# A change to a kernel

A Trainium2 kernel in raw Bass. Each change is traced through the code before it is run; then its result is given, and at the end why.

## The inputs

From the reference program:

~~~python
D_MODEL = 1024
BATCH = 1
SEQ = 1024
DEPTH = 1
DEC_BATCH = 1
DEC_SEQ = 1024
PAST_LEN = 128
MIX_W = D_MODEL
POOL_W = MIX_W // 2
N_POOL = 4
POOL_GROUP = POOL_W // N_POOL
POOL_WINDOWS = (2, 4, 8, 16)
HEAD_DIM = 64
N_HEADS = (MIX_W - POOL_W) // HEAD_DIM
N_KV = 2
GROUP = N_HEADS // N_KV
Q_W = N_HEADS * HEAD_DIM
KV_W = N_KV * HEAD_DIM
IN_W = POOL_W + Q_W + 2 * KV_W
AX_DIM = HEAD_DIM // 2
ROPE_THETA = 10000.0
GRID_W = 64
Q_BLOCK = 128
D_FF = ((8 * D_MODEL // 3 + 255) // 256) * 256
PLE_DIM = 256
EPS = 1e-6
kernel_name = "hybrid_pool_gqa_axial_encoder"
_drawn_inputs = setup_inputs
def setup_inputs(seed: int = 0) -> dict:
    key = jax.random.key(seed)
    ks = jax.random.split(key, 24)
    f32 = jnp.float32
    def nrm(k, shape, scale):
        return jax.random.normal(k, shape, f32) * scale
    def gain(k, shape):
        return 1.0 + 0.05 * jax.random.normal(k, shape, f32)
    return {
        "x_prompt": nrm(ks[0], (BATCH, SEQ, D_MODEL), 1.0),
        "x_sample": nrm(ks[1], (DEC_BATCH, DEC_SEQ, D_MODEL), 1.0),
        "p_prompt": nrm(ks[2], (DEPTH, BATCH, SEQ, PLE_DIM), 1.0),
        "p_sample": nrm(ks[3], (DEPTH, DEC_BATCH, DEC_SEQ, PLE_DIM), 1.0),
        "ln_mix_pre": gain(ks[4], (DEPTH, D_MODEL)),
        "ln_mix_post": gain(ks[5], (DEPTH, D_MODEL)),
        "w_in": nrm(ks[6], (DEPTH, D_MODEL, IN_W), D_MODEL ** -0.5),
        "pool_w": nrm(ks[7], (DEPTH, N_POOL, POOL_GROUP, POOL_GROUP), POOL_GROUP ** -0.5),
        "pool_scale": gain(ks[8], (DEPTH, POOL_W)),
        "q_norm": gain(ks[9], (DEPTH, HEAD_DIM)),
        "k_norm": gain(ks[10], (DEPTH, HEAD_DIM)),
        "w_out": nrm(ks[11], (DEPTH, MIX_W, D_MODEL), MIX_W ** -0.5),
        "ln_ffn_pre": gain(ks[12], (DEPTH, D_MODEL)),
        "ln_ffn_post": gain(ks[13], (DEPTH, D_MODEL)),
        "w_gate": nrm(ks[14], (DEPTH, D_MODEL, D_FF), D_MODEL ** -0.5),
        "w_up": nrm(ks[15], (DEPTH, D_MODEL, D_FF), D_MODEL ** -0.5),
        "w_down": nrm(ks[16], (DEPTH, D_FF, D_MODEL), D_FF ** -0.5),
        "w_ple_proj": nrm(ks[17], (DEPTH, PLE_DIM, D_MODEL), PLE_DIM ** -0.5),
        "w_ple_gate": nrm(ks[18], (DEPTH, D_MODEL, D_MODEL), D_MODEL ** -0.5),
        "b_ple_gate": nrm(ks[19], (DEPTH, D_MODEL), 0.02),
    }
def setup_inputs(seed=0):
    import zlib
    import numpy as np
    out = dict(_drawn_inputs(seed))
    spreads = {}
    factors = {'q_norm': 8.0, 'k_norm': 8.0, 'b_ple_gate': 29.053}
    for name, (base, spread) in spreads.items():
        noise = np.random.default_rng([zlib.crc32(name.encode()), seed]).standard_normal(out[name].shape)
        drawn = base * np.exp(spread * noise) if base else spread * noise
        out[name] = __import__('jax').numpy.asarray(drawn.astype(out[name].dtype))
    for name, factor in factors.items():
        out[name] = (out[name] * factor).astype(out[name].dtype)
    return out
~~~

## The kernel

This version passes the check below. Parts that the changes do not touch are left out, as marked.

~~~python
from contextlib import ExitStack, contextmanager
import numpy as np
import concourse.bass as bass
from concourse import mybir
F32 = mybir.dt.float32
F32R = mybir.dt.float32r
BF16 = mybir.dt.bfloat16
ALU = mybir.AluOpType
ACT = mybir.ActivationFunctionType
AX = mybir.AxisListType
P = 128
D = 1024
SEQ = 1024
NSEQ = 2
KT = D // P
NT = SEQ // P
POOL_W = 512
NPOOL = 4
WINDOWS = (2, 4, 8, 16)
PAD = 8
HD = 64
NH = 8
# ... lines 23 to 26 left out
IN_W = POOL_W + Q_W + 2 * KV_W
# ... lines 28 to 30 left out
PLE = 256
EPS = 1e-6
CH = 512
NCH = NSEQ * SEQ // CH
PARTS = (8, 8, 6)
PART0 = (0, 8, 16)
NHID = DFF // P
GU = tuple(n // 2 for n in PARTS)
DN = 2
# ... lines 40 to 45 left out
    def by(self, ins, n=1):
# ... lines 47 to 62 left out
def misc_schedule():
# ... lines 64 to 72 left out
    order += [("o", 2 * NH - 2), ("o", 2 * NH - 1)]
    return {k: n for n, k in enumerate(order)}
MISC = misc_schedule()
# ... lines 76 to 84 stand in the diff
    x1t_d = nc.dram_tensor("x1_turned", (NCH, P, KT, CH), F32, kind="Internal").ap()
    h2t_d = nc.dram_tensor("h2_turned", (NCH, P, KT, CH), F32, kind="Internal").ap()
    top = ExitStack()
    with top:
        def sem(name):
            return top.enter_context(nc.semaphore(name))
        def sb(stack, name, shape, dt=F32):
            return stack.enter_context(nc.sbuf_tensor(name, shape, dt))
        ps = top.enter_context(nc.psum_tensor("ps", [P, 8, 512], F32))
# ... lines 94 to 103 left out
        waited = {e: sem(f"waited_{n}") for n, e in enumerate(
            (nc.sync, nc.gpsimd, nc.tensor, nc.scalar, nc.vector))}
        def alone(e):
            e.sem_inc(waited[e], 1)
# ... lines 108 to 121 left out
        raw = sb(one, "raw", [P, 2, IN_W])
        heads = sb(one, "heads", [P, NT, NH, HD])
# ... lines 124 to 147 left out
        wout_a = sb(s_w, "wout_a", [P, 2, KT // 2, D], F32R)
# ... lines 149 to 151 left out
        qh = sb(s_c, "qh", [P, 2, 4, 2, HD])
# ... lines 153 to 160 left out
        wout_b = sb(s_d, "wout_b", [P, 2, KT // 2, D], F32R)
        ct = sb(s_d, "ct", [P, 2, 2, KT, P], F32R)
# ... lines 163 to 168 left out
        gpost = sb(s_d, "gpost", [P, D])
        gffn = sb(s_d, "gffn", [P, D])
        s_d.close()
        s_w.close()
        one.close()
# ... lines 174 to 182 stand in the diff
        yrow = sb(two, "yrow", [P, 4, 256])
        gated = sb(two, "gated", [P, 2, CH])
        prod = sb(two, "prod", [P, 2, CH])
        xres = sb(two, "xres", [P, 2, 2, CH])
        sumsq = sb(two, "sumsq", [P, CH])
# ... lines 188 to 193 stand in the diff
            "strip_in7", "strip_hi", "strip_split", "xa_in0", "xa_in1", "x_sum", "x_root", "k_sums", "k_root", "q_sums", "q_root", "h_ready",
            "x_turned", "ht_hi", "ht_split", "kv_done", "u_done", "q_done", "v_hi", "k_raw",
            "v_split", "u_out", "q_out", "u_turned", "u_stored", "k_stack", "k_turned", "k_stored",
            "q_rope", "step_v", "step_a", "step_g", "pw_raw", "pw_hi",
            "score_done", "max_done", "exp_done", "p_turned", "p_hi", "p_split", "pv_done",
            "o_out", "misc_done", "misc_free", "qh_ready", "o_parts", "o_added", "m_ready",
            "xd_in0", "xd_in1", "gains_in", "a_turned", "c_hi", "c_split", "mix_c0", "mix_done",
# ... lines 201 to 207 stand in the diff
        DS = lambda i, n=1: bass.ds(i, n)
        def strip_place(k):
            if k < 2 or k >= KT:
                return raw[:, k % 2, 0:(IN_W if k < KT else D)], f"raw_in{k % 2}"
            if k < KT - 3:
                return early[:, k - 2, :], f"strip_in{k}"
            at = (k - KT + 3) * IN_W
# ... lines 215 to 221 left out
        def _(sp):
            def const(dst, src):
                sp.dma_start(dst, src).then_inc(consts_in, 16)
            def rows_in(n, slot):
                sp.dma_start(xs_a[:, slot, :], x[DS(n), :, :].rearrange("t p d -> p (t d)"))\
                    .then_inc(S[f"xa_in{slot}"], 16)
            def strip(k):
# ... lines 229 to 234 stand in the diff
                sp.dma_start(gin[:], g_mix_pre.rearrange("(k p) -> p k", p=P)).then_inc(S["first_in"], 16)
                sp.dma_start(qtok[:].rearrange("p h d -> p (h d)").rearrange("p (g n) -> p g n", g=NPOOL),
# ... lines 237 to 248 left out
            with sp.Fori(0, NSEQ) as g:
# ... lines 250 to 252 left out
                with sp.Fori(0, NT // 2 - 1) as i:
                    for j in range(2):
                        t = 2 * i + 2 + j
                        sp.wait_ge(S["h_ready"], g * NT + t - 1)
                        rows_in(g * NT + t, j)
                stage_end(sp)
                for k in range(KT, KT + 6):
# ... lines 260 to 273 stand in the diff
                    sp.wait_ge(S["strip_split"], g * 16 + 2 * KT - 1 + k)
                    strip(k)
                def store(t, c, o):
                    n = g * NT + t
                    sp.wait_ge(S["x1_out"], n + 1)
                    sp.dma_start(x1t_d[DS(c), :, :, o:o + P].rearrange("c p k n -> p (c k) n"),
                                 x1t[:]).then_inc(S["x1_stored"], 16)
                    sp.wait_ge(S["h2_out"], n + 1)
                    sp.dma_start(h2t_d[DS(c), :, :, o:o + P].rearrange("c p k n -> p (c k) n"),
                                 h2t[:]).then_inc(S["h2_stored"], 16)
                for t in range(NT):
                    store(t, 2 * g + t // 4, (t % 4) * P)
                    if t + 2 < NT:
                        sp.wait_ge(S["x1_ready"], g * NT + t + 1)
                        sp.dma_start(xs_d[:, t % 2, :], x[DS(g * NT + t + 2), :, :].rearrange("t p d -> p (t d)"))\
                            .then_inc(S[f"xd_in{t % 2}"], 16)
# ... lines 290 to 310 stand in the diff
            def down(b, part):
                half = PARTS[part] // 2
                with sp.Fori(0, DN) as i:
                    load(b + i, 0, cols(w_down, PART0[part], half, i * 512, 512))
                    load(b + i, 1, cols(w_down, PART0[part] + half, half, i * 512, 512))
            def ple(b):
                with sp.Fori(0, NPLE) as i:
# ... lines 318 to 324 stand in the diff
                    b = b + NPLE
                down(b, 0)
                b = b + DN
# ... lines 328 to 336 left out
        def _(pool):
            step = Signal(S["step_g"])
            def go(ins):
                step.by(ins)
                pool.wait_ge(step.sem, step.value)
                alone(pool)
            nc.gpsimd.memset(chan[:], 0.0).then_inc(S["pads_set"], 1)
            with repeat(pool, NSEQ, {step: POOL_STEPS}) as g:
                stages[pool] = (g, 0)
                stage_end(pool)
                def windows(job):
# ... lines 348 to 351 left out
                    lo, hi = 8, 520
                    reach = []
                    for lev in range(grp, -1, -1):
                        reach.insert(0, (lo, hi))
                        d = 2 ** lev // 2 if lev else 0
                        lo, hi = lo - d, hi + d
# ... lines 358 to 370 left out
                    at = 8 if hf == 0 else 512
# ... lines 372 to 376 left out
                    if job >= 1:
                        pool.wait_ge(S["misc_done"], g * NMISC + MISC[("pool", job - 1)] + 1)
                        alone(pool)
                    go(nc.gpsimd.tensor_copy(mt_hl[:, 0, :], m[:, 8:520]))
                    nc.gpsimd.tensor_tensor(mt_hl[:, 1, :], m[:, 8:520], mt_hl[:, 0, :].bitcast(F32),
                                            ALU.subtract).then_inc(S["m_ready"], 1)
                def add_parts(hc):
                    h, half = hc // 2, hc % 2
                    pool.wait_ge(S["misc_free"], g * NMISC + MISC[("o", hc)] + 1)
# ... lines 386 to 400 stand in the diff
                            q_split(h + 1, half)
                    if h:
                        add_parts(2 * h - 2)
                    windows(h)
                    if h:
                        add_parts(2 * h - 1)
# ... lines 407 to 412 stand in the diff
                    pool.dma_start(x2[:, 0, 2 * j:2 * j + 2].bitcast(F32),
                                   h2t_d[DS(c), :, 2 * j:2 * j + 2, :].rearrange("c p k n -> p (c k) n"))\
                        .then_inc(S[f"h2_in{j}"], 16)
            def load_p(c):
                pool.wait_ge(S["pp_turned"], c)
                pool.dma_start(ptok[:], p[DS(c * 4, 4)].rearrange("t p n -> p t n")).then_inc(S["p_in"], 16)
# ... lines 419 to 424 left out
            def store_y(c):
                with pool.Fori(0, NPLE) as i:
                    pool.wait_ge(S["y_out"], c * NPLE + i + 1)
                    pool.dma_start(y[DS(c * 4, 4), :, DS(i * 256, 256)].rearrange("t p n -> p t n"),
                                   yrow[:]).then_inc(S["y_stored"], 16)
            def embedding(c):
# ... lines 431 to 439 stand in the diff
                embedding(c)
                pool.wait_ge(S["doneA"], 2 * (BODIES0 + c * BODIES + GU[0] + NPLE))
                pool.wait_ge(S["h2_split"], 4 * (c + 2))
# ... lines 443 to 445 left out
            pool.wait_ge(S["y_stored"], 16 * NCH * NPLE)
# ... lines 447 to 449 left out
        def _(pe):
            def mm(out, lhs, rhs, start, stop):
                return nc.tensor.matmul(out, lhs, rhs, start=start, stop=stop)
# ... lines 453 to 455 left out
            pe.sem_inc(S["q_done"], 2)
            with pe.Fori(0, NSEQ) as g:
# ... lines 458 to 471 left out
                def first_columns():
                    for k in range(KT):
                        pe.wait_ge(S["strip_split"], g * 16 + k + 1)
                        for out, at, n in ((ps[:, 4, 0:2 * KV_W], POOL_W + Q_W, 2 * KV_W),
# ... lines 476 to 479 left out
                            if k == KT - 1:
                                last.then_inc(S["u_done" if at == 0 else "kv_done"], 1)
# ... lines 482 to 518 left out
                def misc(key):
                    pe.wait_ge(S["misc_free"], g * NMISC + MISC[key])
                def turn_q(h, half):
                    misc(("q", h, half))
                    pe.wait_ge(S["qh_ready"], (g * NH + h) * 2 + half + 1)
                    for t in range(4):
                        last = turn(ps[:, 7, t * P:(t + 1) * P], qh[:, half, t].rearrange("p a d -> p (a d)"))
                    last.then_inc(S["misc_done"], 1)
                def scores(s):
# ... lines 528 to 535 stand in the diff
                            last = mm(ps[:, b + c, :], qs[:, h % 2, u * P:(u + 1) * P],
                                      keys[:, h // GROUP, a, c * 512:(c + 1) * 512], a == 0, a == 1)
                    last.then_inc(S["score_done"], 1)
# ... lines 539 to 547 left out
                def pv(hc, j):
                    h, b = hc // 2, hc % 2
                    pe.wait_ge(S["p_split"], 2 * (g * NSTEP + 4 * hc + 3) + j // 2 + 1)
                    if j == 0 and hc >= 1:
                        pe.wait_ge(S["o_out"], g * 2 * NH + hc)
# ... lines 553 to 558 left out
                def turn_o(hc):
                    misc(("o", hc))
                    pe.wait_ge(S["o_out"], g * 2 * NH + hc + 1)
                    for t in range(4):
                        last = turn(ps[:, 7, t * P:(t + 1) * P], ot[:, t * P:(t + 1) * P])
                    last.then_inc(S["misc_done"], 1)
                def pooled(job):
                    misc(("pool", job))
                    pe.wait_ge(S["m_ready"], g * NH + job + 1)
                    for m, (a, b) in enumerate(((0, 0), (0, 1), (1, 0))):
                        last = mm(ps[:, 7, :], poolw[:, a, job // 2, :], mt_hl[:, b, :], m == 0, m == 2)
                    last.then_inc(S["misc_done"], 1)
# ... lines 571 to 593 left out
                def turn_a(t):
                    n = g * NT + t
                    pe.wait_ge(S["c_split"], n)
                    rows = heads[:, t].rearrange("p h d -> p (h d)")
# ... lines 598 to 618 stand in the diff
                        pe.wait_ge(S["x1_ready"], n + 1)
                        pe.wait_ge(S["h2_out"], n)
                    else:
                        pe.wait_ge(S["h2_ready"], n + 1)
                        pe.wait_ge(S["x1_out"], n + 1)
                    src = (x1, h2)[which]
                    for k in range(KT):
# ... lines 626 to 640 stand in the diff
                stage_end(pe)
            def side(b, sd):
                pe.wait_ge(S["split" + "AB"[sd]], b + 1)
                pe.wait_ge(S[("low_free", "high_free")[sd]], 2 * b)
            def gate_up(b, times, rows=None):
                with pe.Fori(0, times) as i:
                    for sd in range(2):
                        side(b + i, sd)
                        w = wb[:, sd].rearrange("p e (k n) -> p e k n", k=KT)
                        for j in range(2):
                            for k in range(KT):
                                if rows is not None and sd == 0 and j == 0:
                                    pe.wait_ge(S["h2_split"], 4 * rows + k // 2 + 1)
                                for m, (a, e) in enumerate(((0, 0), (0, 1), (1, 0))):
                                    last = mm(ps[:, 2 * sd + j, :], w[:, a, k, j * P:(j + 1) * P],
                                              h2c[:, e, k, :], k == 0 and m == 0, k == KT - 1 and m == 2)
                            last.then_inc(S["done" + "AB"[sd]], 1)
            def down(b, part, tiles, between=None):
                half = PARTS[part] // 2
                for i in range(DN):
                    for sd in range(2):
# ... lines 662 to 666 left out
                        for j in range(4):
                            if sd == 0 and j == 2:
                                pe.wait_ge(S["high_free"], 2 * (b + i))
                            for k in range(half):
                                if i == 0 and j == 0:
                                    pe.wait_ge(S["ff_split"], tiles + sd * half + k + 1)
# ... lines 673 to 677 left out
                            if j % 2:
                                last.then_inc(S["done" + "AB"[sd]], 1)
                    if i == 0 and between:
                        between()
            def token_sums(c):
                pe.wait_ge(S["sum_split"], c + 1)
# ... lines 684 to 701 left out
            def ple(b, c):
                for i in range(NPLE):
                    for sd in range(2):
# ... lines 705 to 707 left out
                        kts = (KT, PLE // P)[sd]
# ... lines 709 to 743 left out
        def _(act):
            copy = lambda out, src, **k: nc.scalar.activation(out, src, ACT.Copy, **k)
# ... lines 746 to 752 left out
            with act.Fori(0, NSEQ) as g:
                stages[act] = (g, 0)
                def strip(k):
                    src, landed = strip_place(k)
                    act.wait_ge(S[landed], strips_landed(g, k))
                    if k < KT:
                        ins = copy(win[:, 0, k, :], src, scale=gin[:, k:k + 1])
                    elif k < KT + 4:
                        ins = copy(wout_a[:, 0, k - KT, :], src)
                    else:
                        ins = copy(wout_b[:, 0, k - KT - 4, :], src)
                    ins.then_inc(S["strip_hi"], 1)
# ... lines 765 to 871 left out
                def post_a(t):
                    n = g * NT + t
                    act.wait_ge(S["mix_done"], 2 * (n + 1))
# ... lines 875 to 885 left out
                def x1_out(t):
# ... lines 887 to 889 left out
                    copy(x1t[:].rearrange("p k n -> p (k n)"), pair(5)).then_inc(S["x1_out"], 1)
                def h2_out(t):
                    n = g * NT + t
                    act.wait_ge(S["h2_turned"], n + 1)
                    act.wait_ge(S["h2_stored"], n * 16)
                    copy(h2t[:].rearrange("p k n -> p (k n)"), pair(5)).then_inc(S["h2_out"], 1)
# ... lines 896 to 909 left out
                h2_out(NT - 2)
                post_b(NT - 1)
# ... lines 912 to 927 stand in the diff
                    act.wait_ge(S["high_free"], 2 * b)
                    nc.scalar.activation(gated[:, j, :], ps[:, j, :], ACT.Silu).then_inc(S["low_free"], 1)
                weights(b + 1, 0)
                for j in range(2):
                    act.wait_ge(S["high_free"], 2 * b + j + 1)
                    copy(ff[:, 0, DS(tile + j), :].rearrange("p k n -> p (k n)"), prod[:, j, :])\
                        .then_inc(S["ff_hi"], 1)
                weights(b + 1, 1)
# ... lines 936 to 938 left out
            def y_rows(c, i):
                act.wait_ge(S["y_turned"], c * NPLE + i + 1)
                act.wait_ge(S["y_stored"], 16 * (c * NPLE + i))
                copy(yrow[:].rearrange("p t n -> p (t n)"), pair(4)).then_inc(S["y_out"], 1)
# ... lines 943 to 946 left out
            def last_down(b, c, ahead):
                for i in range(DN):
# ... lines 949 to 952 left out
                            split_h2(c + 1, j)
                    for q, out in enumerate((gated, prod)):
# ... lines 955 to 961 stand in the diff
                def body(b, i):
                    weights(b, 0)
                    if part == 0:
                        for q in range(2):
                            act.wait_ge(S["doneB"], 2 * (b - 1) + q + 1)
                            copy(ft[:, DS(4 * i + 2 * q, 2), :].rearrange("p k n -> p (k n)"), pair(2 * q))\
                                .then_inc(S[("low_free", "high_free")[q]], 2)
# ... lines 969 to 976 left out
            def x2_pairs(c, i):
                for q in range(2):
                    n = 2 * i + q
                    act.wait_ge(S["x2_ready"], c * 4 + n + 3)
                    copy(x2[:, 0, DS(2 * n, 2), :].rearrange("p k n -> p (k n)"),
                         ft[:, DS(2 * n, 2), :].rearrange("p k n -> p (k n)")).then_inc(S["x2_hi"], 1)
            def embedded_rows(c):
                act.wait_ge(S["sum_done"], c + 1)
                root(rnorm[:], ps[:, 6, :], D).then_inc(S["sum_root"], 1)
                act.wait_ge(S["pp_turned"], c + 1)
                copy(pturn[:, 0].rearrange("p k n -> p (k n)"), pair(4)).then_inc(S["pp_hi"], 1)
            def ple_body(b, c, i, last=False):
                if not last:
                    weights(b + 1, 0)
                for j in range(2):
                    act.wait_ge(S["doneA"], 2 * b + j + 1)
                    act.wait_ge(S["high_free"], 2 * b)
                    nc.scalar.activation(gated[:, j, :], ps[:, j, :], ACT.Sigmoid,
                                         bias=bgate[:, DS(2 * i + j)]).then_inc(S["low_free"], 1)
# ... lines 996 to 1006 left out
            def chunk(b, c, before, ahead=True):
# ... lines 1008 to 1025 left out
                gate_ups(b, GU[2])
                last_down(b + GU[2], c, ahead)
            weights(0, 0)
# ... lines 1029 to 1034 stand in the diff
            chunk(BODIES0 + (NCH - 2) * BODIES, NCH - 1, NCH - 2, False)
            embedded_rows(NCH - 1)
            with act.Fori(0, 2) as i:
# ... lines 1038 to 1041 left out
        def _(dve):
            step = Signal(S["step_v"])
            V = nc.vector
            def go(ins):
                step.by(ins)
                dve.wait_ge(step.sem, step.value)
# ... lines 1048 to 1051 left out
            V.memset(eps[:, 1:2], HD * EPS).then_inc(S["eps_set"], 1)
# ... lines 1053 to 1056 left out
            def head_sums(src, h, done):
                a = tmp_a[:, 0:h, :]
                go(V.tensor_tensor(a, src, src, ALU.mult))
                V.tensor_reduce(small[:, 6:6 + h], a, AX.X, ALU.add).then_inc(done, 1)
            def head_norm_rope(src, h, gain, t, out, rooted, n):
# ... lines 1062 to 1066 left out
                two = lambda ap: ap.rearrange("p h (d e) -> p h d e", e=2)
# ... lines 1068 to 1072 left out
            with repeat(dve, NSEQ, {step: V_STEPS}) as g:
                stages[dve] = (g, 0)
                def strip(k):
                    dve.wait_ge(S["strip_hi"], g * 16 + k + 1)
                    if k < KT:
                        V.scalar_tensor_tensor(out=win[:, 1, k, :], in0=strip_place(k)[0],
                                               scalar=gin[:, k:k + 1], in1=f(win[:, 0, k, :]),
                                               op0=ALU.mult, op1=ALU.subtract).then_inc(S["strip_split"], 1)
                        return
                    w, kk = (wout_a, k - KT) if k < KT + 4 else (wout_b, k - KT - 4)
                    V.tensor_tensor(w[:, 1, kk, :], strip_place(k)[0], f(w[:, 0, kk, :]),
                                    ALU.subtract).then_inc(S["strip_split"], 1)
# ... lines 1085 to 1095 left out
                def project(i, s, ahead, rows=True):
# ... lines 1097 to 1099 left out
                    V.tensor_tensor(values[:, DS(t), :, 1, :].rearrange("p t k d -> p (t k) d"),
                                    ps[:, 4, KV_W:2 * KV_W].rearrange("p (k d) -> p k d", k=NKV),
                                    f(values[:, DS(t), :, 0, :]).rearrange("p t k d -> p (t k) d"),
                                    ALU.subtract).then_inc(S["v_split"], 1)
# ... lines 1104 to 1123 left out
                dve.wait_ge(S["h2_stored"], g * NT * 16)
# ... lines 1125 to 1139 left out
                def o_parts(hc):
                    dve.wait_ge(S["o_added"], g * 2 * NH + hc)
                    dve.wait_ge(S["exp_done"], g * NSTEP + 4 * hc + 4)
                    go(V.reciprocal(recip[:], rowsum[:, 4 * hc:4 * hc + 4]))
                    dve.wait_ge(S["misc_done"], g * NMISC + MISC[("o", hc)] + 1)
                    for e in range(2):
                        last = V.tensor_tensor(
# ... lines 1147 to 1152 stand in the diff
                    h, u = s // NT, s % NT
                    if s + 2 < NSTEP:
                        row_max(s + 2)
                    for half in range(2):
                        dve.wait_ge(S["p_hi"], 2 * (g * NSTEP + s) + half + 1)
                        at = (slice(None), (s // 4) % 2, slice(None), slice(4 * half, 4 * half + 4),
                              slice((u % 4) * P, (u % 4 + 1) * P))
                        V.tensor_tensor(pt[at][:, 1], ps[:, 4 + half, :].rearrange("p (k n) -> p k n", k=4),
                                        f(pt[at][:, 0]), ALU.subtract).then_inc(S["p_split"], 1)
# ... lines 1162 to 1168 left out
                def concat_lo(t, s):
# ... lines 1170 to 1172 left out
                    V.tensor_tensor(ct[:, s, 1, 4:8, :], ps[:, 0, :].rearrange("p (k n) -> p k n", k=4),
                                    f(ct[:, s, 0, 4:8, :]), ALU.subtract).then_inc(S["c_split"], 1)
                def post_a(t):
# ... lines 1176 to 1179 left out
                    V.scalar_tensor_tensor(out=mixn[:], in0=pair(1 + 2 * (t % 2)), scalar=small[:, 6:7],
                                           in1=gpost[:], op0=ALU.mult, op1=ALU.mult)\
                        .then_inc(S["mix_read"], 1)
# ... lines 1183 to 1186 left out
                    dve.wait_ge(S["mix_read"], n + 1)
                    V.tensor_tensor(x1[:], mixn[:], xs_d[:, t % 2, :], ALU.add).then_inc(S["x1_ready"], 1)
                def post_b(t):
                    n = g * NT + t
                    dve.wait_ge(S["x1_root"], n + 1)
                    go(V.reciprocal(small[:, 7:8], small[:, 5:6]))
# ... lines 1193 to 1202 stand in the diff
                    if t + 1 < NT:
                        concat_lo(t + 1, (t + 1) % 2)
                    if t:
                        post_b(t - 1)
                post_a(NT - 1)
                post_b(NT - 1)
                stage_end(dve)
# ... lines 1210 to 1216 stand in the diff
                for j in range(2):
                    dve.wait_ge(S["low_free"], 2 * b + j + 1)
                    dve.wait_ge(S["doneB"], 2 * b + j + 1)
                    V.tensor_tensor(prod[:, j, :], gated[:, j, :], ps[:, 2 + j, :], ALU.mult)\
                        .then_inc(S["high_free"], 1)
                    dve.wait_ge(S["ff_hi"], tiles + j + 1)
                    V.tensor_tensor(ff[:, 1, DS(tile + j), :].rearrange("p k n -> p (k n)"), prod[:, j, :],
                                    f(ff[:, 0, DS(tile + j), :]).rearrange("p k n -> p (k n)"),
                                    ALU.subtract).then_inc(S["ff_split"], 1)
                weights(b + 1, 1)
# ... lines 1227 to 1229 left out
            def add_rows(b, i, q):
                dve.wait_ge(S["doneB"], 2 * b + q + 1)
                rows = ft[:, DS(4 * i + 2 * q, 2), :].rearrange("p k n -> p (k n)")
                V.tensor_tensor(rows, rows, pair(2 * q), ALU.add)\
                    .then_inc(S[("low_free", "high_free")[q]], 2)
# ... lines 1235 to 1241 left out
            def split_h2(c, j):
                dve.wait_ge(S["h2_hi"], 4 * c + j + 1)
                V.tensor_tensor(h2c[:, 1, 2 * j:2 * j + 2], f(x2[:, 0, 2 * j:2 * j + 2]),
                                f(h2c[:, 0, 2 * j:2 * j + 2]), ALU.subtract).then_inc(S["h2_split"], 1)
            def last_down(b, c, ahead):
                go(V.memset(sumsq[:], 0.0))
                for i in range(DN):
                    weights(b + i + 1, 0)
                    if ahead:
                        for j in (2 * i, 2 * i + 1):
# ... lines 1252 to 1258 stand in the diff
                            go(V.tensor_tensor(sumsq[:], sumsq[:], squares[:, j], ALU.add))
# ... lines 1260 to 1268 stand in the diff
                    .then_inc(S["pp_split"], 1)
            def x2_pairs(c, i):
# ... lines 1271 to 1282 left out
                for q in range(2):
                    n = 2 * i + q
                    dve.wait_ge(S["x2_hi"], c * 4 + n + 1)
                    V.tensor_tensor(x2[:, 1, DS(2 * n, 2), :], ft[:, DS(2 * n, 2), :],
                                    f(x2[:, 0, DS(2 * n, 2), :]), ALU.subtract).then_inc(S["x2_split"], 1)
            def ple(b, c, end=False):
                def body(b, i, last):
                    if not last:
                        weights(b + 1, 0)
                    for j in range(2):
                        dve.wait_ge(S["low_free"], 2 * b + j + 1)
                        dve.wait_ge(S["doneB"], 2 * b + j + 1)
                        V.tensor_tensor(prod[:, j, :], gated[:, j, :], ps[:, 2 + j, :], ALU.mult)\
                            .then_inc(S["high_free"], 1)
                    dve.wait_ge(S["high_free"], 2 * b + 2)
                    rows = ft[:, DS(2 * i, 2), :]
                    V.tensor_tensor(rows, rows, prod[:], ALU.add).then_inc(S["y_ready"], 1)
# ... lines 1300 to 1304 left out
            def chunk(b, c, before, ahead=True):
# ... lines 1306 to 1309 left out
                else:
                    gate_up(b, 0, tiles)
                    token_sums(before)
# ... lines 1313 to 1318 stand in the diff
                    b = b + NPLE
                down(b, 0)
                b = b + DN
# ... lines 1322 to 1326 left out
            dve.sem_inc(S["x2_ready"], 2)
# ... lines 1328 to 1332 left out
            with repeat(dve, NCH - 2, {step: 15}) as c:
                chunk(BODIES0 + c * BODIES, c + 1, c)
            chunk(BODIES0 + (NCH - 2) * BODIES, NCH - 1, NCH - 2, False)
# ... lines 1336 to 1341 stand in the diff
    row, col = (t // GRID_W).astype(np.float32), (t % GRID_W).astype(np.float32)
    ax = HD // 2
# ... lines 1344 to 1351 left out
        for side, t0 in enumerate((0, SEQ - PAD)):
# ... lines 1353 to 1356 left out
def kernel(x_prompt, x_sample, p_prompt, p_sample, ln_mix_pre, ln_mix_post, w_in, pool_w, pool_scale,
# ... lines 1358 to 1363 left out
    rows = lambda a, b, n: np.concatenate([np.asarray(a).reshape(NT, P, n), np.asarray(b).reshape(NT, P, n)])
# ... lines 1365 to 1379 left out
~~~

## The check

Each version is built for the chip and then run in the instruction-level simulator with its race detector on. The run must end, and the outputs must be finite and agree with the reference within bounds. A version can fail by a data race, a semaphore race, a deadlock, NaN or inf, wrong values, a read of memory that it has not written, or a refusal by the build. The simulator fills memory that was never written with NaN and refuses most reads of bytes that still belong to an earlier tile.

## Change 1, to the kernel above

~~~diff
--- before.py
+++ after.py
@@ -76,9 +76,9 @@
 NMISC = len(MISC)
 NSTEP = NH * NT
 NCONST = 8
-POOL_STEPS = 2 * sum(n + 5 for n in range(NPOOL)) + 2 * NH
+POOL_STEPS = 2 * sum(n + 5 for n in range(NPOOL)) + 2 * (NH - 1)
 AB_STEPS = 13
-V_STEPS = 136
+V_STEPS = 138
 def encoder_layer(nc, x, p, ident_d, cos_d, sin_d, edge_d, g_mix_pre, g_mix_post, w_in, pool_w,
                   pool_scale, q_norm, k_norm, w_out, g_ffn_pre, g_ffn_post, w_gate, w_up, w_down,
                   w_proj, w_pgate, b_pgate, y):
@@ -174,9 +174,9 @@
         two = ExitStack()
         h2c = sb(two, "h2c", [P, 2, KT, CH], F32R)
         ff = sb(two, "ff", [P, 2, max(PARTS), CH], F32R)
+        raw_b = sb(two, "raw_b", [P, 8 * 256])
+        x2 = sb(two, "x2", [P, 2, KT, CH], F32R)
         ft = sb(two, "ft", [P, KT, CH])
-        x2 = sb(two, "x2", [P, 2, KT, CH], F32R)
-        rawb = sb(two, "rawb", [P, 2, 8 * 256])
         wb = sb(two, "wb", [P, 2, 2, 8 * 256], F32R)
         ptok = sb(two, "ptok", [P, 4, PLE])
         pturn = sb(two, "pturn", [P, 2, 2, CH], F32R)
@@ -188,6 +188,7 @@
         sumhl = sb(two, "sumhl", [P, 2, CH], F32R)
         rnorm = sb(two, "rnorm", [P, CH])
         sqs = sb(two, "sqs", [P, 2, CH])
+        rawb = (sb(two, "raw_a", [P, 8 * 256]), raw_b)
         two.close()
         S = {n: sem(n) for n in (
             "first_in", "raw_in0", "raw_in1", "strip_in2", "strip_in3", "strip_in4", "strip_in5", "strip_in6",
@@ -201,7 +202,7 @@
             "m_sum", "m_root", "mix_read", "x1_ready", "x1_sum", "x1_root", "h2_ready", "x1_turned", "x1_out",
             "h2_turned", "h2_hi", "h2_out", "x1_stored", "h2_stored",
             "rawA", "rawB", "hiA", "hiB", "splitA", "splitB", "doneA", "doneB", "low_free",
-            "high_free", "ff_hi", "ff_split", "h2_in0", "h2_in1", "h2_in2", "h2_in3", "h2_split", "squared", "sum_split", "sum_done", "sum_root", "eps_set",
+            "high_free", "ff_hi", "ff_split", "h2_in0", "h2_in1", "h2_in2", "h2_in3", "h2_split", "squared", "memory_free", "sum_split", "sum_done", "sum_root", "eps_set",
             "xres0", "xres1", "x2_ready", "x2_hi", "x2_split", "p_in", "pp_turned", "pp_hi",
             "pp_split", "y_ready", "y_turned", "y_out", "y_stored", "ones_set", "gains_set",
             "pads_set")}
@@ -229,6 +230,13 @@
                 src = w_in[k * P:(k + 1) * P, :] if k < KT else w_out[(k - KT) * P:(k - KT + 1) * P, :]
                 dst, name = strip_place(k)
                 sp.dma_start(dst, src).then_inc(S[name], 16)
+            def load(b, side, src_a):
+                sp.wait_ge(S["split" + "AB"[side]], b)
+                kts, cols = src_a.shape[1], src_a.shape[2]
+                sp.dma_start(rawb[side][:, 0:kts * cols].rearrange("p (k n) -> p k n", k=kts), src_a)\
+                    .then_inc(S["raw" + "AB"[side]], 16)
+            def cols(w, k0, kts, at, n):
+                return w[k0 * P:(k0 + kts) * P, DS(at, n)].rearrange("(k p) n -> p k n", p=P)
             rows_in(0, 0)
             sp.dma_start(ident[:], ident_d).then_inc(S["first_in"], 16)
             with nc.allow_non_contiguous_dma(reason="gain columns, loaded once"):
@@ -260,14 +268,13 @@
                     sp.wait_ge(S["strip_split"], g * 16 + (k - KT if k < KT + 2 else k - 2) + 1)
                     strip(k)
                 stage_end(sp)
-                sp.dma_start(gpost[:], g_mix_post.partition_broadcast(P)).then_inc(S["gains_in"], 16)
-                sp.dma_start(gffn[:], g_ffn_pre.partition_broadcast(P)).then_inc(S["gains_in"], 16)
+                for k in range(KT + 6, 2 * KT):
+                    sp.wait_ge(S["strip_split"], g * 16 + k - 1)
+                    strip(k)
                 for t in range(2):
                     sp.dma_start(xs_d[:, t, :], x[DS(g * NT + t), :, :].rearrange("t p d -> p (t d)"))\
                         .then_inc(S[f"xd_in{t}"], 16)
-                for k in range(KT + 6, 2 * KT):
-                    sp.wait_ge(S["strip_split"], g * 16 + k - 1)
-                    strip(k)
+                load(0, 0, cols(w_gate, 0, KT, 0, 256))
                 for k in range(2, KT - 3):
                     strip(k)
                 for k in range(2):
@@ -290,21 +297,14 @@
                     else:
                         sp.wait_ge(S["x1_ready"], g * NT + t + 1)
                         rows_in((g * NT + NT + t % 2) % (NSEQ * NT), t % 2)
+                sp.wait_ge(S["rawA"], (g + 1) * 16)
+                alone(sp)
                 for k in range(KT - 3):
                     sp.wait_ge(S[strip_place(k)[1]], (g + 1) * (5 if k < 2 else 1) * 16 + 16)
                     alone(sp)
                 stage_end(sp)
-            for t in range(2):
-                sp.wait_ge(S[f"xa_in{t}"], (NSEQ * (NT // 2) + 1) * 16)
-            def load(b, side, src_a):
-                sp.wait_ge(S["split" + "AB"[side]], b)
-                kts, cols = src_a.shape[1], src_a.shape[2]
-                sp.dma_start(rawb[:, side, 0:kts * cols].rearrange("p (k n) -> p k n", k=kts), src_a)\
-                    .then_inc(S["raw" + "AB"[side]], 16)
-            def cols(w, k0, kts, at, n):
-                return w[k0 * P:(k0 + kts) * P, DS(at, n)].rearrange("(k p) n -> p k n", p=P)
-            def gate_up(b, part):
-                with sp.Fori(0, GU[part]) as i:
+            def gate_up(b, part, first=0):
+                with sp.Fori(first, GU[part]) as i:
                     at = i * 256 + PART0[part] * P
                     load(b + i, 0, cols(w_gate, 0, KT, at, 256))
                     load(b + i, 1, cols(w_up, 0, KT, at, 256))
@@ -318,7 +318,11 @@
                     load(b + i, 0, cols(w_pgate, 0, KT, i * 256, 256))
                     load(b + i, 1, cols(w_proj, 0, PLE // P, i * 256, 256))
             def chunk(b, with_ple):
-                gate_up(b, 0)
+                if with_ple:
+                    gate_up(b, 0)
+                else:
+                    load(0, 1, cols(w_up, 0, KT, 0, 256))
+                    gate_up(b, 0, 1)
                 b = b + GU[0]
                 if with_ple:
                     ple(b)
@@ -386,15 +390,13 @@
                     nc.gpsimd.tensor_tensor(heads[:, 4 * half:4 * half + 4, h, :], oparts[:, 0],
                                             oparts[:, 1], ALU.add).then_inc(S["o_added"], 1)
                 def q_split(h, half):
-                    if h:
-                        pool.wait_ge(S["misc_done"], g * NMISC + MISC[("q", h - 1, half)] + 1)
-                        alone(pool)
+                    pool.wait_ge(S["misc_done"],
+                                 g * NMISC + MISC[("q", h - 1, half if h > 1 else 1)] + 1)
+                    alone(pool)
                     rows = heads[:, 4 * half:4 * half + 4, h, :]
                     go(nc.gpsimd.tensor_copy(qh[:, half, :, 0, :].bitcast(F32R), rows))
                     nc.gpsimd.tensor_tensor(qh[:, half, :, 1, :], rows, qh[:, half, :, 0, :],
                                             ALU.subtract).then_inc(S["qh_ready"], 1)
-                for half in range(2):
-                    q_split(0, half)
                 for h in range(NH):
                     for half in range(2):
                         if h + 1 < NH:
@@ -407,6 +409,8 @@
                 add_parts(2 * NH - 2)
                 add_parts(2 * NH - 1)
                 stage_end(pool)
+                pool.dma_start(gpost[:], g_mix_post.partition_broadcast(P)).then_inc(S["gains_in"], 16)
+                pool.dma_start(gffn[:], g_ffn_pre.partition_broadcast(P)).then_inc(S["gains_in"], 16)
                 stage_end(pool)
             def load_h2(c):
                 for j in range(4):
@@ -431,9 +435,13 @@
                 load_p(c)
                 load_xres(c)
                 store_y(c)
+            pool.wait_ge(S["h2_stored"], CH // P * 16)
+            load_h2(0)
             pool.wait_ge(S["x1_stored"], NSEQ * NT * 16)
             pool.wait_ge(S["h2_stored"], NSEQ * NT * 16)
-            load_h2(0)
+            for t in range(2):
+                pool.wait_ge(S[f"xa_in{t}"], (NSEQ * (NT // 2) + 1) * 16)
+            pool.sem_inc(S["memory_free"], 1)
             pool.wait_ge(S["h2_split"], 4)
             load_h2(1)
             with pool.Fori(0, NCH - 2) as c:
@@ -528,8 +536,8 @@
                     h, u = s // NT, s % NT
                     if s >= 2:
                         pe.wait_ge(S["exp_done"], g * NSTEP + s - 1)
-                    if u == 0:
-                        pe.wait_ge(S["misc_free"], g * NMISC + MISC[("q", h, 1)] + 1)
+                    if u % 4 == 0:
+                        pe.wait_ge(S["misc_free"], g * NMISC + MISC[("q", h, u // 4)] + 1)
                     b = 2 * (s % 2)
                     for a in range(2):
                         for c in range(2):
@@ -598,21 +606,21 @@
                     for k in range(4):
                         last = turn(ps[:, 0, k * P:(k + 1) * P], rows[:, k * P:(k + 1) * P])
                     last.then_inc(S["a_turned"], 1)
-                def mix_half(t, s, c, first):
+                def mix_strip(s, c, k):
+                    wo, kk = (wout_a, k) if k < KT // 2 else (wout_b, k - KT // 2)
+                    for m, (a, b) in enumerate(((0, 0), (0, 1), (1, 0))):
+                        last = mm(ps[:, 1 + 2 * s + c, :], ct[:, s, a, k, :],
+                                  wo[:, b, kk, c * 512:(c + 1) * 512],
+                                  k == 0 and m == 0, k == KT - 1 and m == 2)
+                    if k == KT - 1:
+                        last.then_inc(S["mix_done"], 1)
+                def mix_half(t, s, c):
                     n = g * NT + t
                     if c == 0:
                         pe.wait_ge(S["c_split"], n + 1)
-                        if not first:
-                            pe.wait_ge(S["mix_read"], n - 1)
+                        pe.wait_ge(S["mix_read"], n - 1)
                     for k in range(KT):
-                        if first:
-                            pe.wait_ge(S["strip_split"], g * 16 + KT + k + 1)
-                        wo, kk = (wout_a, k) if k < KT // 2 else (wout_b, k - KT // 2)
-                        for m, (a, b) in enumerate(((0, 0), (0, 1), (1, 0))):
-                            last = mm(ps[:, 1 + 2 * s + c, :], ct[:, s, a, k, :],
-                                      wo[:, b, kk, c * 512:(c + 1) * 512],
-                                      k == 0 and m == 0, k == KT - 1 and m == 2)
-                    last.then_inc(S["mix_done"], 1)
+                        mix_strip(s, c, k)
                 def turn_back(t, which):
                     n = g * NT + t
                     if which == 0:
@@ -626,15 +634,20 @@
                         last = turn(ps[:, 5 + k // 4, (k % 4) * P:(k % 4 + 1) * P], src[:, k * P:(k + 1) * P])
                     last.then_inc(S[("x1_turned", "h2_turned")[which]], 1)
                 turn_a(0)
-                for t in range(NT):
-                    mix_half(t, t % 2, 0, t == 0)
+                turn_a(1)
+                pe.wait_ge(S["c_split"], g * NT + 1)
+                for k in range(KT):
+                    pe.wait_ge(S["strip_split"], g * 16 + KT + k + 1)
+                    for c in range(2):
+                        mix_strip(0, c, k)
+                for t in range(1, NT):
+                    mix_half(t, t % 2, 0)
                     if t + 1 < NT:
                         turn_a(t + 1)
                     if t >= 2:
                         turn_back(t - 2, 1)
-                    mix_half(t, t % 2, 1, False)
-                    if t:
-                        turn_back(t - 1, 0)
+                    mix_half(t, t % 2, 1)
+                    turn_back(t - 1, 0)
                 turn_back(NT - 2, 1)
                 turn_back(NT - 1, 0)
                 turn_back(NT - 1, 1)
@@ -912,16 +925,11 @@
                 x1_out(NT - 1)
                 h2_out(NT - 1)
                 stage_end(act)
-            def weights(b, sd, n):
-                ab = "AB"[sd]
-                act.wait_ge(S["raw" + ab], 16 * (b + 1))
-                act.wait_ge(S["done" + ab], 2 * b)
-                copy(wb[:, sd, 0, 0:n], rawb[:, sd, 0:n]).then_inc(S["hi" + ab], 1)
             def weights(b, sd):
                 ab = "AB"[sd]
-                act.wait_ge(S["raw" + ab], 16 * (b + 1))
+                act.wait_ge(S["raw" + ab], 16 * (b + (2, 1)[sd]))
                 act.wait_ge(S["done" + ab], 2 * b)
-                copy(wb[:, sd, 0], rawb[:, sd]).then_inc(S["hi" + ab], 1)
+                copy(wb[:, sd, 0], rawb[sd][:]).then_inc(S["hi" + ab], 1)
             def gate_up(b, tile, fn=ACT.Silu):
                 for j in range(2):
                     act.wait_ge(S["doneA"], 2 * b + j + 1)
@@ -955,7 +963,7 @@
                         act.wait_ge(S[("low_free", "high_free")[q]], 2 * (b + i + 1))
                         nc.scalar.activation(out[:], ft[:, 4 * i + 2 * q:4 * i + 2 * q + 2, :], ACT.Square)\
                             .then_inc(S["squared"], 1)
-                        if q == 0:
+                        if q == i:
                             weights(b + i + 1, 1)
                 act.wait_ge(S["sum_split"], c + 1)
             def down(b, part, c=None):
@@ -1029,6 +1037,7 @@
             for j in range(4):
                 split_h2(0, j)
             weights(0, 1)
+            act.wait_ge(S["memory_free"], 1)
             chunk(0, 0, None)
             with act.Fori(0, NCH - 2) as c:
                 chunk(BODIES0 + c * BODIES, c + 1, c)
@@ -1147,6 +1156,11 @@
                             oparts[:, e], ps[:, 7, :].rearrange("p (t e d) -> p t e d", t=4, e=2)[:, :, e, :],
                             recip[:].unsqueeze(2).to_broadcast([P, 4, HD]), ALU.mult)
                     last.then_inc(S["misc_free"], 1)
+                for half in range(2):
+                    rows = heads[:, 4 * half:4 * half + 4, 0, :]
+                    go(V.tensor_copy(qh[:, half, :, 0, :].bitcast(F32R), rows))
+                    V.tensor_tensor(qh[:, half, :, 1, :], rows, qh[:, half, :, 0, :], ALU.subtract)\
+                        .then_inc(S["qh_ready"], 1)
                 row_max(0)
                 row_max(1)
                 for s in range(NSTEP):
@@ -1193,10 +1207,10 @@
                     dve.wait_ge(S["h2_turned"], n)
                     V.scalar_tensor_tensor(out=h2[:], in0=x1[:], scalar=small[:, 7:8], in1=gffn[:],
                                            op0=ALU.mult, op1=ALU.mult).then_inc(S["h2_ready"], 1)
-                dve.wait_ge(S["gains_in"], 32 * (g + 1))
                 concat_lo(0, 0)
                 for k in range(KT + 4, 2 * KT):
                     strip(k)
+                dve.wait_ge(S["gains_in"], 32 * (g + 1))
                 for t in range(NT):
                     if t:
                         post_a(t - 1)
@@ -1210,7 +1224,7 @@
             def weights(b, sd):
                 ab = "AB"[sd]
                 dve.wait_ge(S["hi" + ab], b + 1)
-                V.tensor_tensor(wb[:, sd, 1], rawb[:, sd], f(wb[:, sd, 0]), ALU.subtract)\
+                V.tensor_tensor(wb[:, sd, 1], rawb[sd][:], f(wb[:, sd, 0]), ALU.subtract)\
                     .then_inc(S["split" + ab], 1)
             def gate_up(b, tile, tiles):
                 weights(b + 1, 0)
@@ -1252,7 +1266,8 @@
                             split_h2(c + 1, j)
                     for q in range(2):
                         add_rows(b + i, i, q)
-                    weights(b + i + 1, 1)
+                    if i == 0:
+                        weights(b + i + 1, 1)
                     for q, squares in enumerate((gated, prod)):
                         dve.wait_ge(S["squared"], 4 * c + 2 * i + q + 1)
                         for j in range(2):
@@ -1260,9 +1275,11 @@
                 go(V.tensor_copy(sumhl[:, 0, :], sumsq[:]))
                 V.tensor_tensor(sumhl[:, 1, :], sumsq[:], f(sumhl[:, 0, :]), ALU.subtract)\
                     .then_inc(S["sum_split"], 1)
+                weights(b + DN, 1)
             def token_sums(c):
                 dve.wait_ge(S["sum_root"], c + 1)
                 go(V.reciprocal(rnorm[:], rnorm[:]))
+            def embedded_rows(c):
                 dve.wait_ge(S["pp_hi"], c + 1)
                 V.tensor_tensor(pturn[:, 1].rearrange("p k n -> p (k n)"), pair(4),
                                 f(pturn[:, 0]).rearrange("p k n -> p (k n)"), ALU.subtract)\
@@ -1313,6 +1330,7 @@
                     with repeat(dve, 2, {step: 2}) as i:
                         x2_pairs(before, i)
                         gate_up(b + i + 1, 2 * i + 2, tiles + 2 * i + 2)
+                    embedded_rows(before)
                     gate_up(b + 3, 6, tiles + 6)
                     b = b + GU[0]
                     ple(b, before)
@@ -1336,6 +1354,7 @@
             token_sums(NCH - 1)
             with repeat(dve, 2, {step: 2}) as i:
                 x2_pairs(NCH - 1, i)
+            embedded_rows(NCH - 1)
             ple(BODIES0 + (NCH - 1) * BODIES, NCH - 1, True)
 def rope_tables():
     t = np.arange(SEQ)
~~~

### Trace

1. Hunks in order.
- POOL_STEPS drops by 2 and V_STEPS rises by 2.
- `rawb` becomes (raw_a, raw_b); raw_b and x2 now precede ft, and raw_a is last.
- New semaphore `memory_free`.
- SP defines `load` and `cols` early. In stage D it issues strips 14 and 15, then xs_d, then `load(0, 0, ...)`, and waits rawA at the end of each g.
- SP drops the xa_in waits. `gate_up` gains `first`.
- Pool's `q_split(0, ...)` moves to DVE. Pool issues the gpost/gffn DMAs, loads h2 chunk 0 earlier, waits xa_in and increments memory_free.
- PE scores wait per half. The mix of tile 0 goes strip by strip, over banks 1 and 2, after `turn_a(1)`.
- ACT `weights` waits rawA at b+2, and `last_down` moves one weights call. ACT waits memory_free.
- DVE makes qh for head 0, waits for the gains later, moves weights(b+DN,1) and splits off `embedded_rows`.

2. Space of `two` in bytes per partition: h2c 0–32768, ff to 65536, raw_b to 73728, x2 to 106496, ft to 122880, wb to 155648, ptok to 159744, pturn to 167936, yrow to 172032, gated to 176128, prod to 180224, xres to 188416, sumsq to 190464, sumhl to 194560, rnorm to 196608, sqs to 200704, raw_a to 208896. The old rawb took 16384 and the two new tensors take 8192 each, so the total is unchanged.

3. Step counts. Each q_split has one `go`; 16 calls become 14, and the new POOL_STEPS term is 2*(8-1)=14. DVE gains two `go` calls per g: 136 becomes 138. The repeat of 15: last_down has 1+8+1=10, token_sums 1, two x2_pairs trips at 2 each 4, so 15. `embedded_rows` has no `go`. The counts agree.

4. Does the rawA count hold? `load(0, 0, ...)` runs in both g trips, so rawA is 32 before body 1. Body b adds to 16*(b+2), which is what ACT waits: b=0 gives 32, b=1 gives 48. Side B is loaded once at b=0 and waits 16*(b+1). SP's `load(0, 1, ...)` followed by `Fori(1, 4)` covers bodies 1 to 3. At g=1 the second write of raw_a follows SP's own wait rawA>=16, so the two DMAs do not overlap. The wait splitA>=0 is harmless, since nothing has yet read raw_a.

5. Can raw_a collide with stage D buffers? It sits at offset 200704 and above, the last position. The printed stage D tensors are raw 10240, heads 16384, wout_a 32768, wout_b 32768, ct 16384, gpost and gffn 8192. The rest are left out, so the top of s_d cannot be formed. The printed ones sum to 116736, far below 200704; no overlap is shown.

6. What may be written before memory_free? SP writes raw_b; pool writes x2; ACT and DVE write h2c and wb through weights(0,·) and split_h2(0,·). Every later ACT write follows `act.wait_ge(S["memory_free"], 1)`. DVE's weights(1,0) waits hiA from ACT, and prod waits low_free from ACT, so both inherit that wait. SP body 1 waits splitA/splitB >= 1 and touches only raw_a and raw_b. Still in flight may be the last x1t/h2t stores and the xs_a prefetch. Their addresses and `stage_end` are left out. The reordering leaves ff, ft and the bytes from 155648 to 200704 unwritten until the wait. No overlap can be shown.

7. Is the early DRAM read safe? Chunk 0 of h2t_d holds tiles 0–3 of g=0. ACT's h2_out waits `h2_stored >= n * 16` before store n can be issued, so at most one h2 store is in flight. The value 64 therefore means the first four landed, not a mixture of partial DMAs. That heeds the Trainium skill's DMA page on DMAs sharing one semaphore.

8. qh for head 0. DVE copies under `go`, then subtracts and increments qh_ready: values 16g+1 and 16g+2. Pool adds 14 more. Could pool's first increment satisfy PE's wait for head 0's half 1? For h=1 both halves wait MISC[("q", 0, 1)]+1, which PE raises only after waiting 16g+2. The increments are ordered, and the same wait protects qh from overwrite. For half 0 it also covers PE's earlier transpose, as the page states that matmuls complete in order. heads[..., 0, :] is overwritten by add_parts only after DVE's o_parts raises misc_free, later in DVE's stream. The copy and subtract are legal on SBUF, and the F32R view keeps the former rounding.

9. Scores. For u=0..3 columns 0–511 of qs are read, from turn ("q", h, 0). At u=4 the wait is ("q", h, 1). `u // 4` gives 0 and 1. Each misc job waits for its predecessor's misc_free, so a count names one evacuation. The schedule itself is left out, but its PE order is not changed.

10. Mix. turn_a(1) waits c_split>=8g+1, so DVE has finished reading bank 0. Does that close a cycle? DVE runs concat_lo(0,0) before strips 12–15 and before the gains wait, so it needs neither. SP strip 14 waits 13 splits, strip 15 waits 14; the slots raw[0] and raw[1] are those of 12 and 13. PE then accumulates k=0..7 in banks 1 and 2. These are distinct banks, each with one start and one stop, so neither zero region clears the other. mix_done rises twice at k=7. For t=1 banks 3 and 4 are used; for t=2 mix_read>=8g+1 guards the return to banks 1 and 2. At t=7 turn_a is skipped and the last three turn_backs stay.

11. Gains. Pool's broadcasts land in gpost/gffn after stage C's end. DVE waits 32*(g+1), both full counts, before post_a and h2. xs_d is still waited through its own semaphores in D.

12. last_down. At i=0 ACT issues weights(b+1,1) after q=0. At i=1 it issues weights(b+2,1) after both squares, before waiting sum_split. DVE finishes the sums, raises sum_split, then splits side B. ACT's doneB wait needs PE's down only, so no loop appears. SP's rawB load for b+2 needs splitB>=b+2, already given by the i=0 split. The not-ahead call also keeps its one weights.

13. embedded_rows. DVE now reads pair(4) after the two-trip gate_up. Those gate_ups use banks 0–3, and the token sum is bank 6. Does PE wait pp_split earlier than ple? Its line is left out; pturn is consumed by the w_proj product, which belongs in ple. rnorm is still produced by token_sums before x2_pairs. For the final chunk, embedded_rows precedes ple. Rows of pturn hold their old contents until ACT's unchanged copy.

14. No printed line yields a fault. The riskiest new accesses are the prefetch into raw_a during stage D and the writes before memory_free. The first is ordered by the rawA waits and the stage ends, with the top placement against stage D's tensors; the second rests on the address disjointness, partly unseen, since `act.wait_ge(S["memory_free"], 1)` fences only what comes after it. The forecast is a pass, with remaining risk in an overlap race.

Verdict before the run: it passes the check (chance of passing: 76 in 100).

### Result

The version passed the check.

## Why change 1 passed

A near version failed with a semaphore race:

~~~text
SemaphoreRace: Pool (I-696) increments semaphore 159:qh_ready from 2 to 3 and is not ordered after PE (I-2119)'s wait for it >= 2, which can be met by DVE (I-11378) (incremented it to 2) and also by this update: on hardware the wait may pass after either.
~~~

From that version to this one (the hunks that bear on the fault; 11 others are left out):

~~~diff
--- before.py
+++ after.py
@@ -383,5 +391,6 @@
                                             oparts[:, 1], ALU.add).then_inc(S["o_added"], 1)
                 def q_split(h, half):
-                    pool.wait_ge(S["misc_done"], g * NMISC + MISC[("q", h - 1, half)] + 1)
+                    pool.wait_ge(S["misc_done"],
+                                 g * NMISC + MISC[("q", h - 1, half if h > 1 else 1)] + 1)
                     alone(pool)
                     rows = heads[:, 4 * half:4 * half + 4, h, :]
~~~

The place most easily broken is `qh_ready`, which DVE now raises for head 0 and Pool for heads 1 to 7. PE's `turn_q(0, 1)` waits for 16g+2, which DVE's second increment meets.

The near version let Pool start `q_split(1, 0)` after `MISC[("q", h - 1, half)] + 1`. That proves only that PE transposed half 0, so PE might not yet have passed the wait for half 1. The message is exactly this at g=0: Pool's update "from 2 to 3" is "not ordered after PE (I-2119)'s wait for it >= 2", which DVE meets.

The passing line uses `half if h > 1 else 1`. PE raises that `misc_done` count only after its 16g+2 wait, so Pool's first increment comes after it.

For h > 1 the old condition stays. There Pool makes both the increment a wait needs and the next one, in its own order, and the printed code passes with it.

The rule comes from the message: an increment from another engine that could also meet a wait must be ordered after that wait, or after the increments that the wait needs. The overwrite of half 0 was already guarded in the near version, because half 0 had been transposed before Pool overwrote it. Even there Pool's update to 3 needs PE's half 0 transpose, and DVE's increment to 2 is not tied to it. Whether the near version goes wrong on a chip was not run.

The trace in hindsight. The forecast was right. Step 8 decided it: it asked whether Pool's first increment could satisfy PE's wait for head 0's half 1, and closed it with `MISC[("q", 0, 1)]+1`, raised only after the 16g+2 wait. It did not say why the plain condition suffices for h > 1. Steps 5 and 6 rested on left-out stage D tensors, addresses and `stage_end`; step 9 rested on a left-out schedule, and step 13 on PE's left-out wait for `pp_split`. The pass settles those doubts for the simulator only: no overlap, unwritten read or early read of `pturn` was reported.

To carry over. When the first increments of a shared semaphore move to another engine, check that the old engine's first increment is ordered after every wait that the moved increments were meant to satisfy, or after the moved increments themselves, even where the overwrite of the data buffer is already guarded.
